# A change to a kernel

A Trainium2 kernel in raw Bass for eight cores. Each change is traced through the code before it is run; then its result is given, and at the end why.

## The inputs

From the reference program:

~~~python
D_MODEL = 1024
BATCH = 16
SEQ = 2048
DEPTH = 1
SB_HEADS = 8
SB_HEAD_DIM = 64
MLA_HEADS = 8
MLA_NOPE_DIM = 64
MLA_ROPE_DIM = 32
MLA_V_DIM = 64
Q_LORA_RANK = 384
KV_LORA_RANK = 256
D_FF = 2816
CONV_WIDTH = 3
BLOCK_Q = 128
ROPE_BASE = 10000.0
EPS = 1e-6
SB_WIDTH = SB_HEADS * SB_HEAD_DIM
MLA_WIDTH = MLA_HEADS * MLA_V_DIM
MIX_WIDTH = SB_WIDTH + MLA_WIDTH
IN_COLS = 3 * SB_WIDTH + Q_LORA_RANK + KV_LORA_RANK + MLA_ROPE_DIM
MLA_QK_DIM = MLA_NOPE_DIM + MLA_ROPE_DIM
def setup_inputs(seed: int = 0) -> dict:
    key = jax.random.key(seed)
    ks = jax.random.split(key, 20)
    f32 = jnp.float32
    def nrm(k, shape, fan_in):
        return jax.random.normal(k, shape, f32) * (fan_in ** -0.5)
    def gain(k, shape):
        return 1.0 + 0.02 * jax.random.normal(k, shape, f32)
    x = jax.random.normal(ks[0], (BATCH, SEQ, D_MODEL), f32)
    offset = jax.random.randint(ks[1], (BATCH, 1), 0, 1024, dtype=jnp.int32)
    positions = (jnp.arange(SEQ, dtype=jnp.int32)[None, :] + offset).astype(jnp.int32)
    return {
        "x": x,
        "positions": positions,
        "g_mix": gain(ks[2], (DEPTH, D_MODEL)),
        "w_in": nrm(ks[3], (DEPTH, D_MODEL, IN_COLS), D_MODEL),
        "g_cq": gain(ks[4], (DEPTH, Q_LORA_RANK)),
        "w_uq": nrm(ks[5], (DEPTH, Q_LORA_RANK, MLA_HEADS * MLA_QK_DIM), Q_LORA_RANK),
        "g_ckv": gain(ks[6], (DEPTH, KV_LORA_RANK)),
        "w_ukv": nrm(ks[7], (DEPTH, KV_LORA_RANK, MLA_HEADS * (MLA_NOPE_DIM + MLA_V_DIM)), KV_LORA_RANK),
        "g_sb_out": gain(ks[8], (DEPTH, SB_WIDTH)),
        "g_mla_out": gain(ks[9], (DEPTH, MLA_WIDTH)),
        "w_out": nrm(ks[10], (DEPTH, MIX_WIDTH, D_MODEL), MIX_WIDTH),
        "g_ffn": gain(ks[11], (DEPTH, D_MODEL)),
        "w_up": nrm(ks[12], (DEPTH, D_MODEL, 2 * D_FF), D_MODEL),
        "conv_w": nrm(ks[13], (DEPTH, CONV_WIDTH, 2 * D_FF), CONV_WIDTH),
        "conv_b": 0.01 * jax.random.normal(ks[14], (DEPTH, 2 * D_FF), f32),
        "w_down": nrm(ks[15], (DEPTH, D_FF, D_MODEL), D_FF),
        "g_final": gain(ks[16], (D_MODEL,)),
    }
~~~

## The kernel

This version passes the check below. Parts that the changes do not touch are left out, as marked.

~~~python
import contextlib
import math
import numpy as np
import ml_dtypes
import concourse.bass as bass
import concourse.mybir as mybir
from concourse.bass_utils import run_bass_kernel_spmd
F32 = mybir.dt.float32
BF16 = mybir.dt.bfloat16
I32 = mybir.dt.int32
U8 = mybir.dt.uint8
AF = mybir.ActivationFunctionType
ALU = mybir.AluOpType
D = 1024
NCORES = 8
EPS = 1e-6
DFF = 2816
NJ = DFF // 128
SB_SCALE = 64 ** -0.5
MLA_SCALE = 96 ** -0.5
TWO_PI = 2.0 * math.pi
CW1 = 6.28125
CW2 = TWO_PI - CW1
PI_SAFE = 3.1415925
WSLOTS = 4
WCOLS = 11 * 256
class Arena:
    def __init__(self, ap, limit):
        self.ap, self.off, self.limit = ap, 0, limit
# ... lines 30 to 44 left out
    def __init__(self):
        self.taken = [0] * 8
        self.filled = [0] * 8
        self.at = {}
    def use(self, key, bank, takers=1):
        self.filled[bank] += 1
        before = self.taken[bank]
        self.taken[bank] += takers
        self.at[key] = (bank, before, self.filled[bank], self.taken[bank])
class Tally:
    def __init__(self):
        self.n, self.at = 0, {}
    def add(self, key):
        self.n += 1
        self.at[key] = self.n
def build_program(S, NSEQ):
    NB = S // 128
    NT = S // 512
    NU = NSEQ * NT
    assert S % 512 == 0
    nc = bass.Bass("TRN2", target_bir_lowering=False, dynamic_dma_scratch_size=2048)
    def din(name, shape, dt):
        return nc.dram_tensor(name, list(shape), dt, kind="ExternalInput").ap()
    def scratch(name, shape):
        return nc.dram_tensor(name, list(shape), BF16).ap()
# ... lines 70 to 81 left out
    gfin_d = din("g_final", [128, D], F32)
    cw_d = din("cw", [128, 2 * NJ * 4], F32)
    cb_d = din("cbf", [128, 5 * 128], BF16)
    invf_d = din("invf", [128, 16], F32)
    out_d = nc.dram_tensor("out", [NSEQ, S, D], F32, kind="ExternalOutput").ap()
    W16 = {name: scratch("b_" + name, [rows * 128, cols]) for name, rows, cols in (
        ("in", 9, 2048), ("uq", 1, 3 * 768), ("ukv", 1, 2 * 1024), ("out", 4, 2048), ("up", NJ, 2048), ("dn", 8, WCOLS))}
    W32 = {"in": win_d, "uq": wuq_d, "ukv": wukv_d, "out": wout_d, "up": wup_d, "dn": wdn_d}
    WC = {"in": 2048, "uq": 3 * 768, "ukv": 2 * 1024, "out": 2048, "up": 2048, "dn": WCOLS}
    ksb_d = scratch("k_sb", [NSEQ, 4, 128, S])
    vsb_d = scratch("v_sb", [NSEQ, 4, 128, NB * 128])
    kml_d = scratch("k_ml", [NSEQ, 8, 96, S])
    vml_d = scratch("v_ml", [NSEQ, 8, 128, NB * 65])
    def sb_pieces(T):
        return [(pair, hh, kb, max(0, (kb - 4 * T) * 128))
                for pair in range(4) for kb in range(4 * T + 3, -1, -1) for hh in range(2)]
    def ml_pieces(T):
        return [(h, kb, max(0, (kb - 4 * T) * 128)) for h in range(8) for kb in range(4 * T + 3, -1, -1)]
    SBP = [sb_pieces(T) for T in range(NT)]
    MLP = [ml_pieces(T) for T in range(NT)]
    def lags(t, n, k):
        return [t - lag if 0 <= t - lag < n else None for lag in range(k)]
    COST = {"tr": 480, "c": 2240, "ctr": 300, "qk": 1720, "v": 1760, "mA": 920, "mC": 480, "otr": 480,
            "op": 1760, "htr": 480, "ug": 1720, "uv": 1720, "dn": 2400}
    def y_p1(u):
        st = [("norm", u, 0), ("xload", u, 2), ("norm", u, 1), ("xload", u, 3), ("tr", u, 0), ("norm", u, 2),
              ("tr", u, 1), ("norm", u, 3), ("tr", u, 2)]
        if u == 0:
            st.append(("tab", 0, 0))
        return st + [("c", u, 0), ("tr", u, 3), ("c", u, 1), ("ctr", u, 0), ("c", u, 2), ("ctr", u, 1), ("c", u, 3),
                     ("ctr", u, 2)]
    def y_qkv(u):
        st = [("qk", u, 4), ("ctr", u, 3), ("qk", u, 5), ("krope", u, 0), ("qk", u, 6), ("qk", u, 7), ("kstore", u, 0)]
        st += [("qk", u, oc) for oc in range(4)]
        return st + [("v", u, i) for i in range(4)] + [("vstore", u, 0)]
    def y_pro_qkv(u, n):
        return [("on", u, 0), ("qk", n, 4), ("ctr", n, 3), ("on", u, 1), ("qk", n, 5), ("otr", u, 0), ("krope", n, 0),
                ("on", u, 2), ("qk", n, 6), ("otr", u, 1), ("qk", n, 7), ("kstore", n, 0), ("on", u, 3), ("otr", u, 2),
                ("op", u, 0), ("qk", n, 0), ("otr", u, 3), ("op", u, 1), ("qk", n, 1), ("op", u, 2), ("op", u, 3),
                ("op", u, 4), ("qk", n, 2), ("op", u, 5), ("hn", u, 0), ("qk", n, 3), ("op", u, 6), ("hn", u, 1),
                ("op", u, 7), ("htr", u, 0), ("hn", u, 2), ("htr", u, 1), ("hn", u, 3), ("v", n, 0),
                ("v", n, 1), ("htr", u, 2), ("v", n, 2), ("v", n, 3), ("vstore", n, 0), ("htr", u, 3)]
    def y_mp(u):
        st = []
        for t in range(8 + 2):
            if 0 <= t - 1 < 8:
                st.append(("mB", u, t - 1))
            if 0 <= t - 2 < 8:
                st.append(("mC", u, t - 2))
            if t < 8:
                st.append(("mA", u, t))
        return st + [("mstore", u, 0)]
    def y_pro(u):
        st = [("on", u, 0), ("on", u, 1), ("otr", u, 0), ("on", u, 2), ("otr", u, 1), ("on", u, 3), ("otr", u, 2),
              ("otr", u, 3)]
        st += [("op", u, i) for i in range(5)]
        st += [("hn", u, 0), ("op", u, 5), ("hn", u, 1), ("htr", u, 0), ("op", u, 6), ("hn", u, 2), ("htr", u, 1),
               ("op", u, 7), ("hn", u, 3), ("htr", u, 2), ("htr", u, 3)]
        return st
    def y_up(u):
        st = [("hc", u, 0)] if u % NT else []
        for j in range(NJ + 1):
            if j < NJ:
                st.append(("ug", u, j))
            if j:
                st.append(("cv", u, j - 1))
            if j < NJ:
                st += [("uv", u, j), ("cg", u, j)]
            if j:
                st.append(("gt", u, j - 1))
        return st
    def y_down(u):
        st = [("dn", u, i) for i in range(12)]
        st += [("dn", u, 12), ("dn", u, 13), ("en", u, 0), ("dn", u, 14), ("en", u, 1), ("dn", u, 15), ("en", u, 2),
               ("en", u, 3)]
        return st
    def woven(xs, ys):
        def placed(items, cost):
            total = sum(cost) or 1
            at, out = 0, []
            for it, c in zip(items, cost):
                out.append(((at + c / 2) / total, it))
                at += c
            return out
        px = placed(xs, [it[3] for it in xs])
        py = placed(ys, [COST.get(it[0], 1) for it in ys])
        return [it for _, it in sorted(px + py, key=lambda p: p[0])]
    def x_sb(u):
        p = SBP[u % NT]
        out = []
        for t in range(len(p) + 4):
            f = 512 - p[min(t, len(p) - 1)][3]
            out += [("sa", u, t, f), ("sb", u, t, 3 * f)]
        return out
    def x_ml(u):
        p = MLP[u % NT]
        out = []
        for t in range(len(p) + 2):
            f = 512 - p[min(t, len(p) - 1)][2]
            out += [("ma", u, t, f), ("mb", u, t, f)]
        return out
    ORDER = [("xload", 0, 0), ("xload", 0, 1)] + y_p1(0) + y_qkv(0)
    for u in range(NU):
        nx = u + 1 < NU
        ys = [("xload", u + 1, 0), ("xload", u + 1, 1)] if nx else []
        ys += y_mp(u)
        if u >= 2:
            ys += y_down(u - 2)
        ys += y_p1(u + 1) if nx else []
        ys += [("xl", u - 1, i) for i in range(4)] if u >= 1 else []
        if nx and u >= 1:
            ys += y_pro_qkv(u - 1, u + 1)
        elif nx:
            ys += y_qkv(u + 1)
        else:
            ys += y_pro(u - 1)
        ORDER += woven(x_sb(u), ys)
        ORDER += woven(x_ml(u), y_up(u - 1) if u >= 1 else [])
    ORDER += y_down(NU - 2) if NU >= 2 else []
    ORDER += [("xl", NU - 1, i) for i in range(4)] + y_pro(NU - 1) + y_up(NU - 1) + y_down(NU - 1)
    bk = Banks()
    xseq, sp_c, lks_c, lkz_c, kcp_c, xn_c, gt_c, lin_c, hal_c = (Tally() for _ in range(9))
    xn_slot, xn_before = {}, {}
    xn_ring = []
    TRN = {"norm": "tr", "on": "otr", "hn": "htr"}
    slab_no, slab_end, slab_src = {}, [], []
    sb_no, sb_list = {}, []
    a_no, a_list = {}, []
    kv_no, kv_end = {}, []
    ny = 0
    def ybank(key, takers=1):
        nonlocal ny
        bk.use(key, 5 + ny % 3, takers)
        ny += 1
    def slab(item, group, row, end):
        slab_no.setdefault(item, []).append(len(slab_end))
        slab_end.append(end)
        slab_src.append((group, row))
    for it in ORDER:
        kind, u, i = it[0], it[1], it[2]
        b, T = divmod(u, NT)
        if kind == "sa":
            ps = SBP[T]
            s0, _, _, s3 = lags(i, len(ps), 4)
            if s0 is not None:
                pair, hh, kb, ql = ps[s0]
                sb_no[(u, s0)] = len(sb_list)
                sb_list.append((u, s0))
                bk.use((u, "z", s0), s0 % 4)
                if hh == 0 and kb == 4 * T + 3:
                    lkz_c.add((u, pair, 0))
                    lkz_c.add((u, pair, 1))
                    kv_no[(u, "s", pair)] = len(kv_end)
                    kv_end.append((u, "o", pair))
            if s3 is not None and ps[s3][2] > 0:
                lks_c.add((u, s3))
        elif kind == "sb":
            ps = SBP[T]
            _, s1, s2, s3, s4 = lags(i, len(ps), 5)
            if s1 is not None:
                sp_c.add((u, s1))
            if s2 is not None:
                bk.use((u, "c", s2), s2 % 4)
            if s3 is not None:
                a_no[(u, "s", s3)] = len(a_list)
                a_list.append((u, "s", s3))
            if s4 is not None and ps[s4][1] == 0 and ps[s4][2] == 4 * T + 3:
                bk.use((u, "o", ps[s4][0]), 4)
        elif kind == "ma":
            ps = MLP[T]
            s0, s1 = lags(i, len(ps), 2)
            if s0 is not None:
                bk.use((u, "mz", s0), s0 % 3)
                if ps[s0][1] == 4 * T + 3:
                    kv_no[(u, "m", ps[s0][0])] = len(kv_end)
                    kv_end.append((u, "mo", ps[s0][0]))
            if s1 is not None:
                a_no[(u, "m", s1)] = len(a_list)
                a_list.append((u, "m", s1))
        elif kind == "mb":
            ps = MLP[T]
            s2 = lags(i, len(ps), 3)[2]
            if s2 is not None and ps[s2][1] == 4 * T + 3:
                bk.use((u, "mo", ps[s2][0]), 3 + ps[s2][0] % 2)
        elif kind in TRN:
            if kind == "norm":
                xseq.add((u, i))
            n = len(xn_ring)
            xn_slot[(kind, u, i)] = n % 3
            xn_before[(kind, u, i)] = xn_ring[n - 3] if n >= 3 else None
            xn_ring.append((u, TRN[kind], i))
            xn_c.add((kind, u, i))
        elif kind in ("tr", "ctr", "otr", "htr"):
            ybank((u, kind, i))
        elif kind == "c":
# ... lines 277 to 281 left out
            ybank((u, "cb", i), 2)
        elif kind == "qk":
            if i % 2 == 0:
                slab(it, "in", 3 + i // 2, (u, "qk", i + 1))
            ybank((u, "qk", i), 2 if i < 4 else 1)
        elif kind == "v":
            if i == 0:
# ... lines 289 to 297 left out
        elif kind == "mB":
            kcp_c.add((u, i))
        elif kind == "mC":
            ybank((u, "mtr", i))
        elif kind == "op":
# ... lines 303 to 306 left out
        elif kind in ("ug", "uv"):
# ... lines 308 to 310 left out
        elif kind in ("cg", "cv"):
# ... lines 312 to 314 left out
        elif kind == "gt":
            gt_c.add((u, i))
        elif kind == "dn":
            if i % 4 == 0:
                slab(it, "dn", i // 2, (u, "dn", i + 3))
                slab(it, "dn", i // 2 + 1, (u, "dn", i + 3))
            ybank((u, "dn", i))
    at = bk.at
    NW = len(slab_end)
# ... lines 324 to 329 left out
    with contextlib.ExitStack() as es:
        def sbt(name, shape, dt):
            return es.enter_context(nc.sbuf_tensor(name, list(shape), dt))
        def sem(name):
            return es.enter_context(nc.semaphore(name))
        ARENA_BYTES = 221 * 1024 + 512
# ... lines 336 to 365 left out
        LKS = [arena.take([128, 512], BF16) for _ in range(4)]
# ... lines 367 to 402 left out
        banks = [es.enter_context(nc.psum_tensor("pb%d" % i, [128, 512], F32)) for i in range(8)]
# ... lines 404 to 429 left out
        for u, what, p in a_list:
            T = u % NT
# ... lines 432 to 434 left out
            else:
                h, kb, ql = MLP[T][p]
                end = (u, "mo", h) if kb == 0 else None
            if end is None:
                n_av += 1
                a_end.append((d_av, n_av))
            else:
                a_end.append((full[at[end][0]], at[end][2]))
        def is_full(eng, key):
            i, _, n, _ = at[key]
            eng.wait_ge(full[i], n)
            return banks[i]
        def is_taken(eng, key):
            i, _, _, n = at[key]
            eng.wait_ge(free[i], n)
        def freed(key):
            return free[at[key][0]]
        def wait_sp(eng, u, p):
            eng.wait_ge(d_sp, sp_c.at[(u, p)])
        def wait_a(eng, u, what, p):
            is_taken(eng, (u, "c" if what == "s" else "mz", p))
        def wait_av(eng, k):
            if k >= 0:
                s, v = a_end[k]
                eng.wait_ge(s, v)
        def slots_free(done, nw):
            return nw < NW and (nw < WSLOTS or slab_end[nw - WSLOTS] in done)
        def slot_is_free(eng, nw):
            if nw >= WSLOTS:
                is_full(eng, slab_end[nw - WSLOTS])
                old = slab_src[nw - WSLOTS]
                if first[old] == nw - WSLOTS:
                    eng.wait_ge(st_w[nw % WSLOTS], 16 * sum(1 for n in first.values() if n % WSLOTS == nw % WSLOTS and n < nw))
        def slab_landed(eng, n):
            casts = sum(1 for m in first.values() if m % WSLOTS == n % WSLOTS and m <= n)
            if first[slab_src[n]] == n:
                eng.wait_ge(l_c[n % WSLOTS], 16 * casts)
            else:
                eng.wait_ge(l_w[n % WSLOTS], 16 * (n // WSLOTS + 1 - casts))
        def ends_of(it):
            kind, u, i = it[0], it[1], it[2]
            if kind == "c":
                return [(u, "ca", i), (u, "cb", i)]
            if kind == "mA":
                return [(u, "mq", i), (u, "mkv", i)]
            return [(u, kind, i)]
        def wait_conv(eng, u, j, half):
            b, T = divmod(u, NT)
            if T:
                eng.wait_ge((d_cg, d_cv)[half], (b * (NT - 1) + T - 1) * NJ + j + 1)
            else:
                is_taken(eng, (u, ("ug", "uv")[half], j))
        class Own:
            def __init__(self, eng, sem_):
                self.eng, self.sem, self.n = eng, sem_, 0
            def settle(self, ins):
                ins.then_inc(self.sem)
                self.n += 1
                self.eng.wait_ge(self.sem, self.n)
        def tensor_program(pe):
            pe.wait_ge(k_cbf, 16)
            def fill(key):
                i, n, _, _ = at[key]
                if n:
                    pe.wait_ge(free[i], n)
                return banks[i]
            def landed(it):
                for n in slab_no.get(it, []):
                    slab_landed(pe, n)
            def wv(n, rows, cols):
                return wsl[n % WSLOTS][:, 0:rows * cols].rearrange("p (a b) -> p a b", a=rows)
            for it in ORDER:
                kind, u, i = it[0], it[1], it[2]
                b, T = divmod(u, NT)
                landed(it)
                if kind == "sa":
                    ps = SBP[T]
                    s0 = lags(i, len(ps), 1)[0]
                    if s0 is not None:
                        pair, hh, kb, ql = ps[s0]
                        kn = kv_no[(u, "s", pair)]
                        p = fill((u, "z", s0))
                        if hh == 0 and kb == 4 * T + 3:
                            pe.wait_ge(l_k[kn % 2], 16 * (kn // 2 + 1))
                            if pair == 0:
                                for oc in range(4):
                                    is_taken(pe, (u, "qk", oc))
                        ins = pe.matmul(p[:, 0:512 - ql], lhsT=kslot[kn % 2][:, kb * 128:(kb + 1) * 128], rhs=Qz[u % 2][:, 2 * pair + hh, ql:512],
                                        start=True, stop=kb < 4 * T, skip_group_check=True)
# ... lines 524 to 526 left out
                elif kind == "sb":
                    ps = SBP[T]
                    _, _, s2, _, s4 = lags(i, len(ps), 5)
                    if s2 is not None:
                        pair, hh, kb, ql = ps[s2]
                        n = 512 - ql
# ... lines 533 to 540 left out
                        ins.then_inc(full[at[(u, "c", s2)][0]])
                    if s4 is not None:
                        pair, hh, kb, ql = ps[s4]
                        k = a_no[(u, "s", s4)]
# ... lines 545 to 550 left out
                        for q in range(ql // 128, 4):
                            last = kb == 0 and hh == 1 and q == 3
                            ins = pe.matmul(banks[4][:, q * 128 + hh * 64:q * 128 + hh * 64 + 64], lhsT=a_sb[k % 4][:, q * 128 - ql:q * 128 - ql + 128],
                                            rhs=vslot[kn % 2][:, kb * 128 + hh * 64:kb * 128 + hh * 64 + 64],
                                            start=opens and q == ql // 128, stop=last, skip_group_check=True)
                        ins.then_inc(full[4] if kb == 0 and hh == 1 else d_av)
                elif kind == "ma":
                    ps = MLP[T]
                    s0 = lags(i, len(ps), 1)[0]
                    if s0 is not None:
                        h, kb, ql = ps[s0]
                        kn = kv_no[(u, "m", h)]
# ... lines 563 to 573 left out
                elif kind == "mb":
                    ps = MLP[T]
                    s2 = lags(i, len(ps), 3)[2]
                    if s2 is not None:
                        h, kb, ql = ps[s2]
                        k = a_no[(u, "m", s2)]
# ... lines 580 to 586 left out
                        for q in range(ql // 128, 4):
                            last = kb == 0 and q == 3
                            ins = pe.matmul(banks[ob][:, q * 65:q * 65 + 65], lhsT=a_sb[k % 4][:, q * 128 - ql:q * 128 - ql + 128],
                                            rhs=vslot[kn % 2][:, kb * 65:kb * 65 + 65],
                                            start=opens and q == ql // 128, stop=last, skip_group_check=True)
                        ins.then_inc(full[ob] if kb == 0 else d_av)
                elif kind in ("tr", "otr", "htr"):
                    key = (u, kind, i)
                    src = {"tr": "norm", "otr": "on", "htr": "hn"}[kind]
                    ptr = fill(key)[:].bitcast(BF16)
                    pe.wait_ge(d_xn, xn_c.at[(src, u, i)])
# ... lines 598 to 601 left out
                elif kind == "c":
                    is_taken(pe, (u, "tr", i))
                    if i == 0:
                        c0, c1, c2 = slab_no[it]
# ... lines 606 to 614 left out
                    ins.then_inc(full[at[(u, "cb", i)][0]])
                elif kind == "ctr":
                    key = (u, "ctr", i)
                    ptr = fill(key)[:].bitcast(BF16)
                    is_taken(pe, (u, "ca", i))
# ... lines 620 to 622 left out
                    ins.then_inc(full[at[key][0]])
                elif kind == "qk":
                    key = (u, "qk", i)
                    if i % 2 == 0:
                        wqk = wv(slab_no[it][0], 8, 256)
# ... lines 628 to 640 left out
                elif kind == "mA":
                    blk, g = divmod(i, 2)
                    if i == 0:
                        wq, wkv = wv(slab_no[it][0], 3, 768), wv(slab_no[it][1], 2, 1024)
                        for j in range(4):
                            is_taken(pe, (u, "ctr", j))
                    pq, pkv = fill((u, "mq", i)), fill((u, "mkv", i))
                    for kc in range(3):
# ... lines 649 to 652 left out
                    ins.then_inc(full[at[(u, "mkv", i)][0]])
                elif kind == "mC":
                    key = (u, "mtr", i)
                    ptr = fill(key)[:].bitcast(BF16)
# ... lines 657 to 664 left out
                elif kind == "op":
# ... lines 666 to 668 left out
                    if half == 0:
                        is_taken(pe, (u, "otr", blk))
                    p = fill((u, "op", i))
                    for q in range(2):
                        for kc in range(8):
                            ins = pe.matmul(p[:, q * 256:(q + 1) * 256], lhsT=oT[:, kc, blk * 128:(blk + 1) * 128], rhs=wo[q][:, kc, :], start=(kc == 0), stop=(kc == 7))
                    ins.then_inc(full[at[(u, "op", i)][0]])
                elif kind in ("ug", "uv"):
                    if kind == "ug":
                        wu = wv(slab_no[it][0], 8, 256)
                        if i == 0:
                            for blk in range(4):
                                is_taken(pe, (u, "htr", blk))
                    part = 0 if kind == "ug" else 1
                    p = fill((u, kind, i))
                    for kc in range(8):
                        ins = pe.matmul(p[:], lhsT=wu[:, kc, part * 128:(part + 1) * 128], rhs=hF[:, kc, :], start=(kc == 0), stop=(kc == 7))
                    ins.then_inc(full[at[(u, kind, i)][0]])
                elif kind == "dn":
                    q, blk = divmod(i, 4)
                    if blk == 0:
                        wd = [wv(n, 11, 256) for n in slab_no[it]]
                    if i == 0:
                        pe.wait_ge(d_gt, gt_c.at[(u, NJ - 1)])
                    p = fill((u, "dn", i))
                    for j in range(NJ):
                        ins = pe.matmul(p[:, 0:256], lhsT=gT[:, j, blk * 128:(blk + 1) * 128], rhs=wd[j // 11][:, j % 11, :], start=(j == 0), stop=(j == NJ - 1))
                    ins.then_inc(full[at[(u, "dn", i)][0]])
        def scalar_program(act):
            own = Own(act, s_act)
            def evac(key, dst, src, scale=None):
                is_full(act, key)
                if scale is None:
                    ins = act.activation(out=dst, in_=src, func=AF.Copy)
                else:
                    ins = act.activation(out=dst, in_=src, func=AF.Copy, scale=scale)
                ins.then_inc(freed(key))
            def evac_tr(key, dst, parts):
                p = banks[at[key][0]][:].bitcast(BF16)[:, 0:parts * 128]
                evac(key, dst, p.rearrange("p (a b) -> p a b", a=parts))
            def rstd(dst, mid, src):
                own.settle(act.activation(out=mid, in_=src, func=AF.Ln, bias=EPS))
                return act.activation(out=dst, in_=mid, func=AF.Exp, scale=-0.5)
            act.wait_ge(k_cw, 16)
            for it in ORDER:
                kind, u, i = it[0], it[1], it[2]
                b, T = divmod(u, NT)
                if kind == "sa":
                    ps = SBP[T]
                    s1 = lags(i, len(ps), 2)[1]
                    if s1 is not None:
                        n = 512 - ps[s1][3]
                        g = sb_no[(u, s1)]
                        p = is_full(act, (u, "z", s1))
                        if g >= 2:
                            act.wait_ge(d_sp, g - 1)
                        act.activation(out=e_sb[g % 2][:, 0:n], in_=p[:, 0:n], func=AF.Exp).then_inc(freed((u, "z", s1)))
                elif kind == "sb":
                    ps = SBP[T]
                    _, s1, _, s3, _ = lags(i, len(ps), 5)
                    if s3 is not None:
                        n = 512 - ps[s3][3]
                        k = a_no[(u, "s", s3)]
                        p = is_full(act, (u, "c", s3))
                        wait_av(act, k - 4)
                        act.activation(out=a_sb[k % 4][:, 0:n], in_=p[:, 0:n], func=AF.Exp).then_inc(freed((u, "c", s3)))
                    if s1 is not None:
                        n = 512 - ps[s1][3]
                        g = sb_no[(u, s1)]
                        is_taken(act, (u, "z", s1))
                        if g >= 3:
                            u3, p3 = sb_list[g - 3]
                            is_full(act, (u3, "c", p3))
                            if (u3, p3) in lks_c.at:
                                act.wait_ge(d_lks, lks_c.at[(u3, p3)])
                        act.activation(out=sp_sb[g % 3][:, 0:n], in_=e_sb[g % 2][:, 0:n], func=AF.Ln, bias=1.0).then_inc(d_sp)
                elif kind == "ma":
                    ps = MLP[T]
                    s1 = lags(i, len(ps), 2)[1]
                    if s1 is not None:
                        n = 512 - ps[s1][2]
                        k = a_no[(u, "m", s1)]
                        p = is_full(act, (u, "mz", s1))
                        wait_av(act, k - 4)
                        act.activation(out=a_sb[k % 4][:, 0:n], in_=p[:, 0:n], func=AF.Exp, scale=MLA_SCALE).then_inc(freed((u, "mz", s1)))
                elif kind == "tab":
                    for bb in range(NSEQ):
                        for which, dst in ((0, sin_t[bb]), (1, cos_t[bb])):
                            act.wait_ge(d_trv, 2 * bb + which + 1)
                            act.activation(out=dst, in_=rt1, func=AF.Sin).then_inc(d_trig)
                elif kind == "norm":
                    n = xseq.at[(u, i)] - 1
                    c = (n % 8) * 4
# ... lines 762 to 765 left out
                    rstd(stat[:, c + 2:c + 3], stat[:, c + 1:c + 2], stat[:, c:c + 1]).then_inc(d_rms)
                elif kind == "tr" and i % 2 == 0:
                    evac_tr((u, "tr", i), hT[:, :, i * 128:(i + 1) * 128], 8)
                elif kind == "c":
                    scs = sc[i % 2]
# ... lines 771 to 780 left out
                    rstd(scs[:, 4:6], scs[:, 2:4], scs[:, 0:2]).then_inc(d_crms)
                elif kind == "ctr" and i % 2 == 0:
                    evac_tr((u, "ctr", i), cT[:, :, i * 128:(i + 1) * 128], 5)
                elif kind == "qk":
                    key = (u, "qk", i)
                    p = banks[at[key][0]]
                    if i < 4:
# ... lines 788 to 795 left out
                elif kind == "mB":
# ... lines 797 to 807 left out
                    act.activation(out=ktm[s][:, :, 0:64], in_=kvv[:, :, 0:64], func=AF.Copy).then_inc(d_mcopy)
                elif kind == "mC" and i % 2 == 0:
                    blk, g = divmod(i, 2)
                    key = (u, "mtr", i)
# ... lines 812 to 816 left out
                    act.activation(out=kmst[0:96, g * 4:g * 4 + 4, blk * 128:(blk + 1) * 128], in_=ptr[0:96, 512:1024].rearrange("p (a b) -> p a b", a=4), func=AF.Copy).then_inc(freed(key))
                elif kind == "on":
                    if i == 0:
                        if u >= 1:
# ... lines 821 to 828 left out
                    rstd(sos[:, 4:6], sos[:, 2:4], sos[:, 0:2]).then_inc(d_oms)
                elif kind == "otr" and i % 2 == 0:
                    evac_tr((u, "otr", i), oT[:, :, i * 128:(i + 1) * 128], 8)
                elif kind == "hn":
                    n = u * 4 + i
                    c = 32 + (n % 4) * 4
                    is_taken(act, (u, "op", 4 + i))
                    own.settle(act.activation(out=junk, in_=x1[:, i, :], func=AF.Square, scale=D ** -0.5, accum_out=stat[:, c:c + 1]))
                    rstd(stat[:, c + 2:c + 3], stat[:, c + 1:c + 2], stat[:, c:c + 1]).then_inc(d_hms)
                elif kind == "htr" and i % 2 == 0:
                    evac_tr((u, "htr", i), hF[:, :, i * 128:(i + 1) * 128], 8)
                elif kind in ("cg", "cv"):
                    half = 0 if kind == "cg" else 1
                    key = (u, "ug" if half == 0 else "uv", i)
                    cj = i * 2 + half
                    dst = (cg if half == 0 else cv)[i % 2]
                    p = is_full(act, key)
                    if u * NJ + i >= 2:
                        act.wait_ge(d_gt, u * NJ + i - 1)
                    act.activation(out=dst, in_=p[:], func=AF.Identity, scale=cw[:, cj, 2:3], bias=cw[:, cj, 3:4]).then_inc(d_lin)
                    if T < NT - 1:
                        if i == 0 and half == 0 and T:
                            act.wait_ge(d_hc, b * (NT - 1) + T)
                        act.activation(out=halo[:, cj, :], in_=p[:, 510:512], func=AF.Copy).then_inc(d_hal)
                elif kind == "gt":
                    wait_conv(act, u, i, 0)
                    if u * NJ + i >= 2:
                        act.wait_ge(d_sg, u * NJ + i - 1)
                    act.activation(out=th[i % 2], in_=cg[i % 2], func=AF.Tanh, scale=0.5).then_inc(d_th)
                elif kind == "en":
                    n = u * 4 + i
                    c = 64 + (n % 4) * 4
                    if i == 0:
                        act.wait_ge(d_sg, (u + 1) * NJ)
                    is_taken(act, (u, "dn", 12 + i))
                    own.settle(act.activation(out=junk, in_=x1[:, i, :], func=AF.Square, scale=D ** -0.5, accum_out=stat[:, c:c + 1]))
                    rstd(stat[:, c + 2:c + 3], stat[:, c + 1:c + 2], stat[:, c:c + 1]).then_inc(d_yms)
        def vector_program(dve):
            own = Own(dve, s_dve)
            def evac(key, dst, src, scale=None):
                is_full(dve, key)
                if scale is None:
                    ins = dve.tensor_copy(dst, src)
                else:
                    ins = dve.tensor_scalar(out=dst, in0=src, scalar1=scale, scalar2=None, op0=ALU.mult)
                ins.then_inc(freed(key))
            def evac_tr(key, dst, parts):
                p = banks[at[key][0]][:].bitcast(BF16)[:, 0:parts * 128]
                evac(key, dst, p.rearrange("p (a b) -> p a b", a=parts))
            def mul(out, a, b_, op=ALU.mult):
                return dve.tensor_tensor(out=out, in0=a, in1=b_, op=op)
            def xn_free(k):
                if xn_before[k] is not None:
                    is_full(dve, xn_before[k])
                return xn[xn_slot[k]]
            dve.wait_ge(k_gmix, 16)
            for it in ORDER:
                kind, u, i = it[0], it[1], it[2]
                b, T = divmod(u, NT)
                if kind == "sa":
                    ps = SBP[T]
                    s3 = lags(i, len(ps), 4)[3]
                    if s3 is not None:
                        pair, hh, kb, ql = ps[s3]
                        if kb > 0:
                            g = sb_no[(u, s3)]
                            lk = LKS[(pair % 2) * 2 + hh]
                            wait_sp(dve, u, s3)
                            is_full(dve, (u, "c", s3))
                            if kb == 4 * T + 3:
                                dve.wait_ge(d_lkz, lkz_c.at[(u, pair, hh)])
                            else:
                                dve.wait_ge(d_lks, lks_c.at[(u, s3 - 2)])
                            mul(lk[:, ql:512], lk[:, ql:512], sp_sb[g % 3][:, 0:512 - ql], ALU.add).then_inc(d_lks)
                elif kind == "sb":
                    ps = SBP[T]
                    s4 = lags(i, len(ps), 5)[4]
                    if s4 is not None and ps[s4][1] == 1 and ps[s4][2] == 0:
                        pair = ps[s4][0]
                        if u >= 2 and pair == 0:
                            dve.wait_ge(d_xn, xn_c.at[("on", u - 2, 3)])
                        evac((u, "o", pair), o_sb[u % 2][:, :, pair * 128:(pair + 1) * 128], banks[4][:].rearrange("p (a b) -> p a b", a=4))
                elif kind == "mb":
                    ps = MLP[T]
                    s2 = lags(i, len(ps), 3)[2]
                    if s2 is not None and ps[s2][1] == 0:
                        h = ps[s2][0]
                        key = (u, "mo", h)
                        ov = is_full(dve, key)[:, 0:260].rearrange("p (a b) -> p a b", a=4)
                        if u >= 1 and h == 0:
                            dve.wait_ge(d_xn, xn_c.at[("on", u - 1, 3)])
                        rs = rec[h % 4]
                        own.settle(dve.reciprocal(rs, ov[:, :, 64]))
                        mul(o_ml[:, :, h * 64:(h + 1) * 64], ov[:, :, 0:64], rs.unsqueeze(2).to_broadcast([128, 4, 64])).then_inc(freed(key))
                elif kind == "tab":
                    dve.wait_ge(k_invf, 16)
                    for bb in range(NSEQ):
                        dve.wait_ge(l_pos, 16 * (bb + 1))
                        own.settle(dve.tensor_copy(posf, posi))
                        own.settle(mul(ang, invf.unsqueeze(1).to_broadcast([128, NB, 16]), posf.unsqueeze(2).to_broadcast([128, NB, 16])))
                        for which, shift in ((0, 0.0), (1, 0.25)):
                            own.settle(dve.tensor_scalar(out=rt0, in0=ang, scalar1=1.0 / TWO_PI, scalar2=shift, op0=ALU.mult, op1=ALU.add))
                            own.settle(dve.tensor_copy(ki, rt0))
                            own.settle(dve.tensor_copy(rt0, ki))
# ... lines 933 to 936 left out
                            if which == 1:
                                own.settle(dve.tensor_scalar(out=rt1, in0=rt1, scalar1=math.pi / 2, scalar2=None, op0=ALU.add))
                            dve.tensor_scalar(out=rt1, in0=rt1, scalar1=PI_SAFE, scalar2=-PI_SAFE, op0=ALU.min, op1=ALU.max).then_inc(d_trv)
                elif kind == "norm":
                    n = xseq.at[(u, i)] - 1
                    c = (n % 8) * 4
                    dve.wait_ge(d_rms, n + 1)
                    dst = xn_free(it)
                    dve.scalar_tensor_tensor(out=dst, in0=xt[n % 2], scalar=stat[:, c + 2:c + 3], in1=gmix, op0=ALU.mult, op1=ALU.mult).then_inc(d_xn)
                elif kind == "tr" and i % 2 == 1:
                    evac_tr((u, "tr", i), hT[:, :, i * 128:(i + 1) * 128], 8)
                elif kind == "c":
                    n = u * 4 + i
# ... lines 950 to 953 left out
                    if i >= 2:
                        is_full(dve, (u, "ctr", i - 2))
                    for nm, lo, hi, s_ in (("ca", 0, 384, 4), ("cb", 384, 640, 5)):
                        key = (u, nm, i)
# ... lines 958 to 960 left out
                        ins.then_inc(freed(key))
                elif kind == "ctr" and i % 2 == 1:
                    evac_tr((u, "ctr", i), cT[:, :, i * 128:(i + 1) * 128], 5)
                elif kind == "krope":
                    if u == 0:
# ... lines 966 to 976 left out
                    mul(kro[:, :, 16:32], rq[2], rq[3], ALU.add).then_inc(d_kro)
                elif kind == "qk":
                    key = (u, "qk", i)
                    p = banks[at[key][0]]
                    if i < 4:
# ... lines 982 to 990 left out
                elif kind == "mB":
# ... lines 992 to 1012 left out
                    dve.tensor_copy(vmst4[:, g * 4:g * 4 + 4, blk, 0:64], kvv[:, :, 64:128]).then_inc(freed(key))
                elif kind == "mC" and i % 2 == 1:
                    blk, g = divmod(i, 2)
                    key = (u, "mtr", i)
# ... lines 1017 to 1021 left out
                    dve.tensor_copy(kmst[0:96, g * 4:g * 4 + 4, blk * 128:(blk + 1) * 128], ptr[0:96, 512:1024].rearrange("p (a b) -> p a b", a=4)).then_inc(freed(key))
                elif kind == "on":
                    if u == 0 and i == 0:
                        dve.wait_ge(k_gob, 16)
# ... lines 1026 to 1031 left out
                    ins.then_inc(d_xn)
                elif kind == "otr" and i % 2 == 1:
                    evac_tr((u, "otr", i), oT[:, :, i * 128:(i + 1) * 128], 8)
                elif kind == "op":
                    half, blk = divmod(i, 4)
# ... lines 1037 to 1041 left out
                    mul(xs, p[:], xs, ALU.add).then_inc(freed(key))
                elif kind == "hn":
                    n = u * 4 + i
                    if n == 0:
# ... lines 1046 to 1049 left out
                    dve.scalar_tensor_tensor(out=dst, in0=x1[:, i, :], scalar=stat[:, c + 2:c + 3], in1=gffn, op0=ALU.mult, op1=ALU.mult).then_inc(d_xn)
                elif kind == "htr" and i % 2 == 1:
                    evac_tr((u, "htr", i), hF[:, :, i * 128:(i + 1) * 128], 8)
                elif kind == "hc":
                    dve.wait_ge(d_hal, (b * (NT - 1) + T) * NJ * 2)
# ... lines 1055 to 1076 left out
                elif kind == "gt":
                    dve.wait_ge(d_th, u * NJ + i + 1)
                    s = i % 2
                    dve.scalar_tensor_tensor(out=cg[s], in0=th[s], scalar=1.0, in1=cg[s], op0=ALU.add, op1=ALU.mult).then_inc(d_sg)
                elif kind == "dn":
                    q, blk = divmod(i, 4)
                    key = (u, "dn", i)
                    p = is_full(dve, key)
                    xs = x1[:, blk, q * 256:(q + 1) * 256]
# ... lines 1086 to 1093 left out
        def pool_program(pool):
            done = set()
            nw = 0
            def weights():
                nonlocal nw
                while slots_free(done, nw):
                    group, row = slab_src[nw]
                    if first[(group, row)] == nw:
                        slot_is_free(pool, nw)
                        pool.dma_start(out=wsl[nw % WSLOTS][:, 0:WC[group]], in_=W32[group][row * 128:(row + 1) * 128, :]).then_inc(l_c[nw % WSLOTS], 16)
                    nw += 1
# ... lines 1105 to 1107 left out
            pool.memset(vmst.rearrange("p a b -> p (a b)"), 1.0).then_inc(k_vone)
            for it in ORDER:
                kind, u, i = it[0], it[1], it[2]
                b, T = divmod(u, NT)
                if kind == "sa":
                    ps = SBP[T]
                    s0 = lags(i, len(ps), 1)[0]
                    if s0 is not None and ps[s0][1] == 0 and ps[s0][2] == 4 * T + 3:
                        pair = ps[s0][0]
                        gp = u * 4 + pair
# ... lines 1118 to 1139 left out
        def sync_program(sp):
            known, done = set(), set()
            nw = 0
            def weights():
                nonlocal nw
                while slots_free(done, nw):
                    group, row = slab_src[nw]
                    if first[(group, row)] != nw:
                        if group not in known:
                            for slot, n in last_store[group].items():
                                sp.wait_ge(st_w[slot], 16 * n)
                            known.add(group)
                        slot_is_free(sp, nw)
                        sp.dma_start(out=wsl[nw % WSLOTS][:, 0:WC[group]], in_=W16[group][row * 128:(row + 1) * 128, :]).then_inc(l_w[nw % WSLOTS], 16)
                    nw += 1
            def keep(it):
                for n in slab_no.get(it, []):
                    group, row = slab_src[n]
                    if first[(group, row)] == n:
                        slab_landed(sp, n)
                        sp.dma_start(out=W16[group][row * 128:(row + 1) * 128, :], in_=wsl[n % WSLOTS][:, 0:WC[group]]).then_inc(st_w[n % WSLOTS], 16)
            def load_kv(u, what, i):
# ... lines 1162 to 1165 left out
                L = 512 * (T + 1)
# ... lines 1167 to 1178 left out
            def kv_after(u, what, i):
                seq = [("s", k) for k in range(4)] + [("m", k) for k in range(8)]
                n = u * 12 + seq.index((what, i)) + 2
                if n < NU * 12:
                    u2, k = divmod(n, 12)
                    load_kv(u2, *seq[k])
            weights()
            for it in ORDER:
                kind, u, i = it[0], it[1], it[2]
                b, T = divmod(u, NT)
                keep(it)
                if kind == "xload":
                    n = u * 4 + i
                    tb = T * 4 + i
                    if n >= 2:
                        sp.wait_ge(d_xn, xn_c.at[("norm", (n - 2) // 4, (n - 2) % 4)])
                    if i < 2 and u >= 3:
                        is_full(sp, (u - 3, "op", 7))
# ... lines 1197 to 1213 left out
                elif kind == "kstore":
                    for oc in range(4, 8):
                        is_taken(sp, (u, "qk", oc))
                    sp.dma_start(out=ksb_d[b, :, :, T * 512:(T + 1) * 512].rearrange("a p c -> p a c"), in_=kst).then_inc(st_k, 16)
                elif kind == "vstore":
# ... lines 1219 to 1230 left out
                elif kind == "sb":
                    ps = SBP[T]
                    s4 = lags(i, len(ps), 5)[4]
                    if s4 is not None and ps[s4][1] == 1 and ps[s4][2] == 0:
                        kv_after(u, "s", ps[s4][0])
                elif kind == "mb":
                    ps = MLP[T]
                    s2 = lags(i, len(ps), 3)[2]
                    if s2 is not None and ps[s2][1] == 0:
                        kv_after(u, "m", ps[s2][0])
                elif kind == "xl":
                    tb = T * 4 + i
                    if u:
# ... lines 1244 to 1251 left out
            for i in range(4):
                sp.wait_ge(st_y[i], 16 * NU)
        with nc.Block() as block:
            block.tensor(tensor_program)
# ... lines 1256 to 1262 left out
    def slabs(w, cols):
        k, n = w.shape
        return np.ascontiguousarray(w.reshape(k // 128, 128, n // cols, cols).transpose(2, 1, 0, 3).reshape(n // cols * 128, k // 128 * cols))
# ... lines 1266 to 1282 left out
    def bc(v):
        return np.ascontiguousarray(np.broadcast_to(np.asarray(v, f32)[None, :], (128, v.shape[0])))
# ... lines 1285 to 1311 left out
_PROG_CACHE = {}
def kernel(**inputs):
    x = np.asarray(inputs["x"], np.float32)
    pos = np.asarray(inputs["positions"], np.int32)
    B, S, _ = x.shape
# ... lines 1317 to 1323 left out
    NB = S // 128
    in_maps = []
    for c in range(ncores):
# ... lines 1327 to 1329 left out
        m["pos"] = np.ascontiguousarray(p)
        in_maps.append(m)
    res = run_bass_kernel_spmd(nc, in_maps, core_ids=list(range(ncores)))
    out = np.concatenate([np.asarray(r["out"], np.float32) for r in res.results], axis=0)
    return out
~~~

## The check

Each version is built for the chip and then run in the instruction-level simulator with its race detector on. The run must end, and the outputs must be finite and agree with the reference within bounds. A version can fail by a data race, a semaphore race, a deadlock, NaN or inf, wrong values, a read of memory that it has not written, or a refusal by the build. The simulator fills memory that was never written with NaN and refuses most reads of bytes that still belong to an earlier tile.

## Change 1, to the kernel above

~~~diff
--- before.py
+++ after.py
@@ -124,10 +124,10 @@
     def y_mp(u):
         st = []
         for t in range(8 + 2):
+            if 0 <= t - 2 < 8:
+                st.append(("mC", u, t - 2))
             if 0 <= t - 1 < 8:
                 st.append(("mB", u, t - 1))
-            if 0 <= t - 2 < 8:
-                st.append(("mC", u, t - 2))
             if t < 8:
                 st.append(("mA", u, t))
         return st + [("mstore", u, 0)]
@@ -155,6 +155,20 @@
         st += [("dn", u, 12), ("dn", u, 13), ("en", u, 0), ("dn", u, 14), ("en", u, 1), ("dn", u, 15), ("en", u, 2),
                ("en", u, 3)]
         return st
+    TWO = ("tr", "c", "ctr", "qk", "v", "mC", "otr", "htr", "op", "dn")
+    def ahead(ys):
+        out, last = [], None
+        for it in ys:
+            if it[0] in TWO:
+                if last is None:
+                    out.append(it)
+                else:
+                    out.insert(last, it)
+                last = len(out)
+                out.append(("e_" + it[0], it[1], it[2]))
+            else:
+                out.append(it)
+        return out
     def woven(xs, ys):
         def placed(items, cost):
             total = sum(cost) or 1
@@ -180,7 +194,7 @@
             f = 512 - p[min(t, len(p) - 1)][2]
             out += [("ma", u, t, f), ("mb", u, t, f)]
         return out
-    ORDER = [("xload", 0, 0), ("xload", 0, 1)] + y_p1(0) + y_qkv(0)
+    ORDER = ahead([("xload", 0, 0), ("xload", 0, 1)] + y_p1(0) + y_qkv(0))
     for u in range(NU):
         nx = u + 1 < NU
         ys = [("xload", u + 1, 0), ("xload", u + 1, 1)] if nx else []
@@ -195,10 +209,10 @@
             ys += y_qkv(u + 1)
         else:
             ys += y_pro(u - 1)
-        ORDER += woven(x_sb(u), ys)
+        ORDER += woven(x_sb(u), ahead(ys))
         ORDER += woven(x_ml(u), y_up(u - 1) if u >= 1 else [])
-    ORDER += y_down(NU - 2) if NU >= 2 else []
-    ORDER += [("xl", NU - 1, i) for i in range(4)] + y_pro(NU - 1) + y_up(NU - 1) + y_down(NU - 1)
+    ORDER += ahead(y_down(NU - 2)) if NU >= 2 else []
+    ORDER += ahead([("xl", NU - 1, i) for i in range(4)] + y_pro(NU - 1)) + y_up(NU - 1) + ahead(y_down(NU - 1))
     bk = Banks()
     xseq, sp_c, lks_c, lkz_c, kcp_c, xn_c, gt_c, lin_c, hal_c = (Tally() for _ in range(9))
     xn_slot, xn_before = {}, {}
@@ -712,6 +726,9 @@
             act.wait_ge(k_cw, 16)
             for it in ORDER:
                 kind, u, i = it[0], it[1], it[2]
+                if kind in TWO:
+                    continue
+                kind = kind.removeprefix("e_")
                 b, T = divmod(u, NT)
                 if kind == "sa":
                     ps = SBP[T]
@@ -884,6 +901,9 @@
             dve.wait_ge(k_gmix, 16)
             for it in ORDER:
                 kind, u, i = it[0], it[1], it[2]
+                if kind in TWO:
+                    continue
+                kind = kind.removeprefix("e_")
                 b, T = divmod(u, NT)
                 if kind == "sa":
                     ps = SBP[T]
~~~

### Trace

1. Hunks in order.
- `y_mp`: `mC` for t-2 now precedes `mB` for t-1. It touches the banks 5 to 7 that `ybank` gives out and the tally `kcp_c`.
- `TWO` and `ahead`: ten kinds are split. The item itself goes before the previous split item's `e_` marker, and its own `e_` marker stays at the old place.
- `ORDER`: `ahead` wraps the prologue, the `ys` woven with `x_sb`, and the tail. It does not wrap `y_up`.
- `scalar_program` and `vector_program`: an item of a `TWO` kind is skipped, and its branch runs at the `e_` marker. The tensor program still acts at the bare item.

2. Does the splitting keep each engine's list well formed? With A then B, `ahead` first gives `A, e_A`. Then `out.insert(last, B)` gives `A, B, e_A`, any non-split items follow, and `e_B` ends the list. `last` is taken after the insert, so it is the index of `e_B`. PE runs one split item ahead of ACT and DVE. `removeprefix("e_")` touches none of the other kinds, since "en" does not begin with "e_". `COST.get(it[0], 1)` gives each marker cost 1. The tallies and `ybank` match bare kinds only, so no bank is counted twice.

3. Are three rotating banks enough? In `y_p1`, `c` takes two banks and one neighbour takes the third. For example `c0` goes before `e_tr2`, and `tr3` goes after `e_tr2` and before `e_c0`, so tr3, ca0 and cb0 make three. `c1` follows `e_c0` in the list, so its two banks have an evacuation placed earlier. This closes in isolation.

4. The `y_mp` list becomes mA0 mB0 mA1 mC0 mC1 e_mC0 mB1 mA2 mC2 e_mC1 mB2 mA3 and so on, ending mA7 mC7 e_mC6 mB7 e_mC7 mstore. Banks for u = 0 count from that phase's own start: mA0 takes slots 0 and 1, mA1 takes 2 and 0, mC0 takes 1, mC1 takes 2. `mC1` therefore needs the slot that mB1 frees, and mB1 is placed after it. mB1's own bank input is mA1, which PE has already issued, and e_mC0 needs mC0, also issued. Taken alone, PE stalls and then goes on. mC2 likewise needs slot 2 from e_mC1, which waits for mC1. The remaining waits of mC and mB are on lines left out.

5. A PE item now stands ahead of the DVE item that feeds it. Is that still safe once attention items are woven between the two? The danger is an attention item on DVE that needs PE work of the same step. One exists: in DVE's `sb`, when `ps[s4]` has hh 1 and kb 0, `evac((u, "o", pair), ...)` calls `is_full`, a wait on `full[4]`. PE raises it inside the same `sb`: `ins.then_inc(full[4] if kb == 0 and hh == 1 else d_av)`. Placement decides the matter.

6. Take u = 0, T = 0, with a next unit. After mB7 the raw list is mC7, mstore, norm(1,0), xload, norm(1,1), xload, tr(1,0). There is no y_down or xl part for u = 0. `ahead` inserts tr(1,0) before e_mC7, giving mB7, tr(1,0), e_mC7, mstore, norm(1,0). PE at `tr` executes `pe.wait_ge(d_xn, xn_c.at[(src, u, i)])` with src "norm". The increment is DVE's `scalar_tensor_tensor(...).then_inc(d_xn)` in norm(1,0), later in ORDER.

7. Y positions by cost.
- Two xloads 2, eight mA 7360, eight mC 3840, eight mB 8, seven e_mC 7: 11217 before tr(1,0).
- tr(1,0) is 480 wide, so its centre is 11457.
- e_mC7 is at 11697.5, mstore at 11698.5, norm(1,0) at 11699.5.
- Total: y_mp with xloads and all markers 11219. y_p1 is 6 + 1920 + 8960 + 900 + 11 = 11797. y_qkv is 13760 + 300 + 7040 + 3 + 13 = 21116. The sum is 44132.
- tr(1,0) lies at 0.25961 and norm(1,0) at 0.26510.

8. X positions for T = 0. Each pair has eight pieces with f = 128, 128, 256, 256, 384, 384, 512, 512, each step costing 4f, so 10240 per pair. Four pairs give 40960, and four trailing steps of 2048 give 49152. Pair 0's last piece is index 7, so its s4 comes at i = 11. Step 11 is piece 11, with f = 256. Before it stand 10240 + 512 + 512 + 1024 = 12288. Its `sa` takes 256, so `sb` starts at 12544 with cost 768 and centre 12928. The fraction is 12928 / 49152 = 0.26302.

9. So 0.25961 < 0.26302 < 0.26510: `sb` 11 falls between tr(1,0) and norm(1,0). `SBP[0][7]` is pair 0, hh 1, kb 0, so the evacuation condition holds.
- PE reaches tr(1,0) before `sb` 11 and waits for `d_xn` from norm(1,0).
- DVE reaches `sb` 11 before norm(1,0) and waits for `full[4]`, whose increment is PE's `sb` 11.
The bare wait cannot be met by an earlier value: u = 0 made only norms 0 to 3, and `xn_c` counts the norms in order, so the wait demands the fifth increment. No `on` or `hn` occurs earlier. For bank 4 this is the first filling, so DVE waits for 1 and nothing else raises `full[4]` before it.

10. Could reordering on the chip break the cycle? The Trainium skill says that PE's matrix products start and complete in program order, with only weight loads pulled ahead, and that VectorE's queue is strict FIFO. Neither engine passes its blocked instruction. In the old order norm(1,0) came before tr(1,0), so PE never held back `sb` 11 for work that DVE had yet to reach past `sb` 11.

11. Does the sequence length matter? u = 0 always has T = 0, and `ys` for u = 0 with a next unit does not depend on S. With sixteen sequences of 2048 on eight cores, NU is 8, so a next unit exists.

12. Other places, briefly. The same kind of inversion recurs wherever a split item precedes its producer, for instance mC before mB, or otr before `on`. The ACT and DVE skips are symmetric. Pool and sync handling of the split kinds is partly left out. No new operand or buffer appears, so the build has nothing new to refuse on space.

13. Weighing. The prologue before u = 0 holds no attention items, so it should run through. The cycle of step 9 then closes on every schedule, since it rests only on list order. No fault that precedes it with certainty was found. The forecast is a deadlock in unit 0, with PE at tr(1,0) and DVE at the evacuation of pair 0.

Verdict before the run: it deadlocks (chance of passing: 3 in 100).

### Result

The version deadlocked.

~~~text
DeadlockException: Deadlock detected!
simulate(): machine quiescent with 5 timeline(s) still parked — deadlock:
  Core 0: PE waits for DVE, DVE waits for PE.
  Core 0: PE is stuck at I-633 (EventSemaphore, just before kernel.py:614): d_xn (Sem160) is 4 and must be >= 5. DVE I-36757 (TensorScalarPtr, kernel.py:965) would add 1, but comes 9 instructions after I-36748, where DVE is stuck; 91 more instructions would add to it.
  Core 0: DVE is stuck at I-36748 (EventSemaphore, just before kernel.py:888): full4 (Sem104) is 0 and must be >= 1. PE I-649 (Matmult, kernel.py:567) would add 1, but comes 16 instructions after I-633, where PE is stuck; 63 more instructions would add to it.
  Core 0: SP is stuck at I-45072 (EventSemaphore, just before kernel.py:1191): full4 (Sem104) is 0 and must be >= 1. PE I-649 (Matmult, kernel.py:567) would add 1, but comes 16 instructions after I-633, where PE is stuck; 63 more instructions would add to it.
  Core 0: PL is stuck at I-44123 (EventSemaphore, just before kernel.py:1145): full2 (Sem102) is 5 and must be >= 8. PE I-677 (Matmult, kernel.py:554) would add 1, but comes 44 instructions after I-633, where PE is stuck; 524 more instructions would add to it.
  Core 0: ACT is stuck at I-24556 (EventSemaphore, just before kernel.py:716): full6 (Sem106) is 17 and must be >= 18. PE I-641 (Matmult, kernel.py:614) would add 1, but comes 8 instructions after I-633, where PE is stuck; 323 more instructions would add to it.
~~~

## Trying a fix

Step 9 found it: d_xn stays 4 where tr(1,0) needs 5, and full4 stays 0. `out.insert(last, it)` passes the feeder. A repair can keep `tr`, `mC`, `otr` and `htr` behind their `norm`, `mB`, `on` and `hn`; bounding the insertion covers all four and keeps PE's lead.

~~~diff
--- before.py
+++ after.py
@@ -157,4 +157,5 @@
         return st
     TWO = ("tr", "c", "ctr", "qk", "v", "mC", "otr", "htr", "op", "dn")
+    FED = {"tr": "norm", "mC": "mB", "otr": "on", "htr": "hn"}
     def ahead(ys):
         out, last = [], None
@@ -164,4 +165,6 @@
                     out.append(it)
                 else:
+                    if it[0] in FED:
+                        last = max(last, out.index((FED[it[0]], it[1], it[2])) + 1)
                     out.insert(last, it)
                 last = len(out)
~~~

Each transpose now follows its feeder. With mC1 directly after mB1, it takes the bank that mB1 frees, and mA2 takes the other one and the one freed by e_mC0. Later rounds repeat this, and `c` still finds two free banks. PE now meets mC1 before mA2. The main risk is a left-out guard of `mB`, or a left-out Pool or sync branch that acts at a bare split item. It should pass. Chance of passing: 83 in 100.

The patched version passed the check.

The run confirms that the bound ends the deadlock; the patched version was not run on a chip. It cures the fault by restoring an order, giving up PE's lead over `norm`, `mB` and `on` where it had passed them. The entry for `htr` changes no position, since every `htr` already stood after its `hn`; no run tested `otr` alone. "Later rounds repeat this" is wrong about the banks: by step 4's count mC2 takes slot 2, which e_mC1 frees, and mA3 takes the two slots that mB2 frees. Both stand earlier in the list, so the forecast is unharmed. The waits of mC and mB on left-out lines were not read; for them the try rests on the run.

## Why change 1 failed

The rule comes from the code's own list order: an item may not precede its producer when the producing engine waits, in between, on the consumer's later work. `ahead` asks nothing about producers, and `woven` can put such a wait between the two. In the order before the change, `norm` already stood before its `tr`, so PE never waited there for work that DVE had yet to reach past an attention item.

A chip would hang too (not run): the Trainium skill says VectorE's queue is strict FIFO and matmuls keep program order.

The trace in hindsight. Steps 5 to 9 decided it and hold: the result prints both waits as step 9 derived them, and the three fractions recount.

Step 4 left mC's waits open on left-out lines, and the result does not settle them. Of step 12's further inversions, the patched version removes both, mC before mB and otr before `on`. Since it mends them together with `tr`, its pass does not show whether either would have hung alone.

To carry over. When a change moves one engine's items earlier in a shared order, check that each moved item still follows its producer or, where it does not, that nothing woven in between makes the producing engine wait for the moved engine's later work.
